# A change to a kernel

A Trainium2 kernel in Tile. Each change is traced through the code before it is run; then its result is given, and at the end why.

## The inputs

From the reference program:

~~~python
D_MODEL = 1024
BATCH = 1
SEQ = 256
DEPTH = 2
POOL_WIDTH = 512
POOL_WINDOWS = (2, 4, 8, 16)
POOL_GROUPS = len(POOL_WINDOWS)
POOL_GROUP_DIM = POOL_WIDTH // POOL_GROUPS
GLA_HEADS = 4
GLA_DK = 64
GLA_DV = 128
GLA_KEY_WIDTH = GLA_HEADS * GLA_DK
GLA_VAL_WIDTH = GLA_HEADS * GLA_DV
GLA_GATE_RANK = 16
GLA_GATE_TAU = 16.0
GLA_CHUNK = 64
MLA_HEADS = 8
MLA_Q_RANK = 384
MLA_KV_RANK = 256
MLA_NOPE = 64
MLA_ROPE = 32
MLA_V = 64
MLA_QK = MLA_NOPE + MLA_ROPE
MLA_VAL_WIDTH = MLA_HEADS * MLA_V
ROPE_BASE = 10000.0
Q_BLOCK = 128
N_BRANCH = 3
D_FF = -(-8 * D_MODEL // (3 * 256)) * 256
EPS = 1e-6
IN_SIZES = (POOL_WIDTH, GLA_KEY_WIDTH, GLA_KEY_WIDTH, GLA_VAL_WIDTH, GLA_VAL_WIDTH, GLA_GATE_RANK,
            MLA_Q_RANK, MLA_KV_RANK, MLA_ROPE, N_BRANCH * D_MODEL)
IN_WIDTH = sum(IN_SIZES)
IN_OFFSETS = tuple(int(v) for v in np.cumsum(IN_SIZES)[:-1])
kernel_name = "hybrid_pool_gla_mla_sandwich"
_drawn_inputs = setup_inputs
def setup_inputs(seed: int = 0) -> dict:
    key = jax.random.key(seed)
    ks = jax.random.split(key, 24)
    f32 = jnp.float32
    def dense(k, shape, fan_in):
        return jax.random.normal(k, shape, f32) * (fan_in ** -0.5)
    def gain(k, shape):
        return 1.0 + 0.02 * jax.random.normal(k, shape, f32)
    x = jax.random.normal(ks[0], (BATCH, SEQ, D_MODEL), f32)
    offsets = jax.random.randint(ks[1], (BATCH, 1), 0, 4096, dtype=jnp.int32)
    positions = offsets + jnp.arange(SEQ, dtype=jnp.int32)[None, :]
    return {
        "x": x,
        "positions": positions,
        "norm_pre_mix": gain(ks[2], (DEPTH, D_MODEL)),
        "norm_post_mix": gain(ks[3], (DEPTH, D_MODEL)),
        "norm_pre_ffn": gain(ks[4], (DEPTH, D_MODEL)),
        "norm_post_ffn": gain(ks[5], (DEPTH, D_MODEL)),
        "w_in": dense(ks[6], (DEPTH, D_MODEL, IN_WIDTH), D_MODEL),
        "w_pool": dense(ks[7], (DEPTH, POOL_GROUPS, POOL_GROUP_DIM, POOL_GROUP_DIM), POOL_GROUP_DIM),
        "pool_scale": gain(ks[8], (DEPTH, POOL_WIDTH)),
        "w_a": dense(ks[9], (DEPTH, POOL_WIDTH, D_MODEL), POOL_WIDTH),
        "w_gla_a2": dense(ks[10], (DEPTH, GLA_GATE_RANK, GLA_KEY_WIDTH), GLA_GATE_RANK),
        "b_gla_a": 0.1 * jax.random.normal(ks[11], (DEPTH, GLA_KEY_WIDTH), f32),
        "gla_norm": gain(ks[12], (DEPTH, GLA_VAL_WIDTH)),
        "w_b": dense(ks[13], (DEPTH, GLA_VAL_WIDTH, D_MODEL), GLA_VAL_WIDTH),
        "mla_q_norm": gain(ks[14], (DEPTH, MLA_Q_RANK)),
        "w_mla_uq": dense(ks[15], (DEPTH, MLA_Q_RANK, MLA_HEADS * MLA_QK), MLA_Q_RANK),
        "mla_kv_norm": gain(ks[16], (DEPTH, MLA_KV_RANK)),
        "w_mla_ukv": dense(ks[17], (DEPTH, MLA_KV_RANK, MLA_HEADS * (MLA_NOPE + MLA_V)), MLA_KV_RANK),
        "w_c": dense(ks[18], (DEPTH, MLA_VAL_WIDTH, D_MODEL), MLA_VAL_WIDTH),
        "w_o": dense(ks[19], (DEPTH, D_MODEL, D_MODEL), D_MODEL),
        "w_ffn_gu": dense(ks[20], (DEPTH, D_MODEL, 2 * D_FF), D_MODEL),
        "w_ffn_down": dense(ks[21], (DEPTH, D_FF, D_MODEL), D_FF),
    }
def setup_inputs(seed=0):
    import zlib
    import numpy as np
    out = dict(_drawn_inputs(seed))
    spreads = {}
    factors = {'norm_post_ffn': 3.187,
     'pool_scale': 10.543,
     'gla_norm': 14.198,
     'mla_q_norm': 8.0,
     'mla_kv_norm': 8.0}
    for name, (base, spread) in spreads.items():
        noise = np.random.default_rng([zlib.crc32(name.encode()), seed]).standard_normal(out[name].shape)
        drawn = base * np.exp(spread * noise) if base else spread * noise
        out[name] = __import__('jax').numpy.asarray(drawn.astype(out[name].dtype))
    for name, factor in factors.items():
        out[name] = (out[name] * factor).astype(out[name].dtype)
    return out
~~~

## The kernel

This version passes the check below. Parts that the changes do not touch are left out, as marked.

~~~python
import math
from contextlib import ExitStack
import numpy as np
import concourse.bass as bass
import concourse.tile as tile
from concourse import mybir
from concourse.masks import make_identity
from concourse._compat import with_exitstack
F32 = mybir.dt.float32
F32R = mybir.dt.float32r
I32 = mybir.dt.int32
BF16 = mybir.dt.bfloat16
AF = mybir.ActivationFunctionType
ALU = mybir.AluOpType
AX = mybir.AxisListType
P = 128
D = 1024
T = 256
NT = T // P
DEPTH = 2
KC = D // P
W_POOL = (2, 4, 8, 16)
GH, GDK, GDV, GR = 4, 64, 128, 16
CH = 64
QR, KVR = 384, 256
MH, NOPE, ROPE, MV = 8, 64, 32, 64
QK = NOPE + ROPE
DFF = 2816
FB = DFF // 256
FK = DFF // P
EPS = 1e-6
TAU = 16.0
C1 = QR + KVR + ROPE + GR
BIG = -3.0e38
NXB = 2
SLIP = (12, 15)
WARM = 16
XAT = [1, 3]
G_U, G_QK, G_V, G_R, G_A, G_C, G_B = 0, 1, 2, 3, 4, 6, 8
def _bits(x, n):
    e = math.frexp(x)[1]
    q = 2.0 ** (e - n)
    return math.floor(x / q) * q
def _parts(x, n, m):
    out = []
    for _ in range(m):
        p = _bits(x, n)
        out.append(p)
        x -= p
    return out
@with_exitstack
def hybrid_trunk(ctx, tc, x_in, xT_in, pos, invf, gcol, gains, small, wc1, wp, wuq, wukv, wabc, wo, wgu, wdn, out):
    nc = tc.nc
    const = ctx.enter_context(tc.tile_pool(name="const", bufs=1))
    act = ctx.enter_context(tc.tile_pool(name="act", bufs=1))
    wpool = ctx.enter_context(tc.tile_pool(name="w", bufs=1))
    stat = ctx.enter_context(tc.tile_pool(name="stat", bufs=2))
    mm = ctx.enter_context(tc.tile_pool(name="mm", bufs=4, space=bass.MemoryType.PSUM))
    sm = ctx.enter_context(tc.tile_pool(name="sm", bufs=4, space=bass.MemoryType.PSUM))
    def order(a, b):
        tc.add_manual_dep(b.ins, a.ins.name, mybir.DependencyInfo(mybir.DependencyClass.NoSync, mybir.DependencyReason.DATA),
                          reason="issue order")
    def bank(name):
        return mm.tile([P, 512], F32, tag="mm", name=name)
    def sbank(name):
        return sm.tile([P, 512], F32, tag="sm", name=name)
    loads = []
    def small_load(behind, out, in_):
        order(behind, nc.sync.dma_start(out=out, in_=in_))
    def unit(src, n, where=None, made=None, parts=1, eng=nc.vector):
        raw = wpool.tile([P, 1024], F32, tag="raw", name="raw", bufs=4)
        cut = [slice(k * n // parts, (k + 1) * n // parts) for k in range(parts)]
        for s in cut:
            loads.append(nc.sync.dma_start(out=raw[:, s], in_=src[:, s]))
        if where is None:
            hi = wpool.tile([P, 1024], F32R, tag="whi", name="whi", bufs=7)
            lo = wpool.tile([P, 1024], F32R, tag="wlo", name="wlo", bufs=7)
        else:
            pool, th, bh, tl, bl = where
            hi = pool.tile([P, 1024], F32R, tag=th, name="vhi", bufs=bh)
            lo = pool.tile([P, 1024], F32R, tag=tl, name="vlo", bufs=bl)
# ... lines 82 to 87 left out
    def mm3(ps, xh, xl, wh, wl, start, stop):
        nc.tensor.matmul(ps, lhsT=xh, rhs=wh, start=start, stop=False)
        nc.tensor.matmul(ps, lhsT=xl, rhs=wh, start=False, stop=False)
        nc.tensor.matmul(ps, lhsT=xh, rhs=wl, start=False, stop=stop)
    def group(src, nu, xT, name, late=0, units=None, where=None, made=None, run=None):
        ps = [bank(f"{name}{t}") for t in range(NT)]
        held = []
        for i in range(nu):
# ... lines 96 to 100 left out
            if i < nu - late:
                i, hi, lo = held.pop()
                for j in range(2):
                    kc = 2 * i + j
                    for t in range(NT):
                        xh, xl = xT(t, kc)
                        s = slice(512 * j, 512 * j + 512)
                        mm3(ps[t], xh, xl, hi[:, s], lo[:, s], kc == 0, kc == 2 * nu - 1)
        turns = [(t, q) for t in range(NT) for q in range(0, len(held), 2)]
        for t, q in turns:
            todo = [(2 * i + j, hi[:, 512 * j:512 * j + 512], lo[:, 512 * j:512 * j + 512])
                    for i, hi, lo in held[q:q + 2] for j in range(2)]
            for kc, wh, wl in todo:
                xh, _ = xT(t, kc)
                nc.tensor.matmul(ps[t], lhsT=xh, rhs=wh, start=kc == 0, stop=False)
                i = nc.tensor.matmul(ps[t], lhsT=xh, rhs=wl, start=False, stop=False)
                if run is not None and t == 0:
                    run.append(i)
            for kc, wh, wl in todo:
                _, xl = xT(t, kc)
                i = nc.tensor.matmul(ps[t], lhsT=xl, rhs=wh, start=False, stop=kc == 2 * nu - 1)
                if run is not None and t == 0:
                    run.append(i)
        return ps
    def slip_in(run, fed):
        for f, at in zip(fed, SLIP):
            order(f[1], run[at])
    def group_t(src, nu, xT, name):
        ps = [bank(f"{name}{b}") for b in range(2)]
        for i in range(nu):
            hi, lo = unit(src(i), 1024)
            for j in range(2):
                kc = 2 * i + j
                xh, xl = xT(kc)
                for c in range(4):
                    o = ps[c // 2][:, (c % 2) * T:(c % 2 + 1) * T]
                    s = slice(512 * j + c * P, 512 * j + (c + 1) * P)
                    for n, (a, b) in enumerate(((hi, xh), (lo, xh), (hi, xl))):
                        nc.tensor.matmul(o, lhsT=a[:, s], rhs=b, start=kc == 0 and c % 2 == 0 and n == 0,
                                         stop=kc == 2 * nu - 1 and c % 2 == 1 and n == 2, skip_group_check=True)
        return ps
    ident = const.tile([P, P], F32, name="ident")
    make_identity(nc, ident)
    warm = act.tile([P, 512], BF16, tag="junk", name="warm", bufs=1)
    nc.vector.memset(warm, 0.0)
    table = const.tile([P, 1], F32, name="table")
    nc.scalar.copy(out=table, in_=warm[:, :1])
    wps = sbank("warm")
    def warm_up(n):
        for _ in range(n):
            nc.tensor.matmul(wps[:, :T], lhsT=warm[:, :P], rhs=warm[:, :T], start=True, stop=True)
    warm_up(WARM)
    x = [act.tile([P, D], F32, tag=f"x{t}", name=f"x{t}") for t in range(NT)]
    gc0 = const.tile([P, KC], F32, name="gc0")
    half = const.tile([P, 8], F32, name="half")
    nc.gpsimd.memset(half, -0.5)
    causal = const.tile([P, 2 * P], F32, name="causal")
    nc.gpsimd.memset(causal, 0.0)
    nc.gpsimd.affine_select(out=causal[:, P:], in_=causal[:, P:], pattern=[[-1, P]], compare_op=ALU.is_ge,
                            fill=BIG, base=0, channel_multiplier=1)
    keep = const.tile([P, P], F32, name="keep")
    nc.gpsimd.memset(keep, 1.0)
    nc.gpsimd.affine_select(out=keep, in_=keep, pattern=[[1, P]], compare_op=ALU.is_ge,
                            fill=0.0, base=0, channel_multiplier=-1)
    nc.gpsimd.affine_select(out=keep[:, CH:], in_=keep[:, CH:], pattern=[[0, P - CH]], compare_op=ALU.is_ge,
                            fill=0.0, base=-CH, channel_multiplier=1)
    ones = const.tile([P, P], F32, name="ones")
    nc.gpsimd.memset(ones, 1.0)
    rcnt = const.tile([P, 4, 16], F32, name="rcnt")
    for g, w in enumerate(W_POOL):
        for t in range(16):
            if t < w - 1 or t == 0:
                nc.gpsimd.memset(rcnt[:, g, t:t + 1], 1.0 / (t + 1))
        nc.gpsimd.memset(rcnt[:, g, w - 1:], 1.0 / w)
    def pow_half(out_, in_, n):
        nc.gpsimd.tensor_tensor(out=out_, in0=in_, in1=half[:, :n], op=ALU.pow)
    def evac_split(hi, lo, src, scale=None):
        if scale is None:
            a = nc.scalar.copy(out=hi, in_=src)
            b = nc.vector.tensor_sub(out=lo, in0=src, in1=hi.bitcast(F32))
        else:
            a = nc.scalar.mul(out=hi, in_=src, mul=scale)
            b = nc.vector.scalar_tensor_tensor(out=lo, in0=src, scalar=scale, in1=hi.bitcast(F32),
                                               op0=ALU.mult, op1=ALU.subtract)
        return a, b
    def feed(src, hi, lo, t, h, scale=None):
        ps = sbank("tp")
        for j in range(4):
            tp = nc.tensor.transpose(out=ps[:, j * P:(j + 1) * P], in_=src[:, j * P:(j + 1) * P], identity=ident)
        o = (slice(None), slice(4 * h, 4 * h + 4), slice(t * P, (t + 1) * P))
        p3 = ps.rearrange("p (a b) -> p a b", a=4)
        hi_op, lo_op = evac_split(hi[o], lo[o], p3, scale)
        return p3, tp, hi_op, lo_op
    def new_hT():
        return (act.tile([P, KC, T], F32R, tag="hTh", name="hTh"), act.tile([P, KC, T], F32R, tag="hTl", name="hTl"))
    def token_scale(t, behind=None):
        st = stat.tile([P, 4], F32, tag="st", name="pst", bufs=2)
        junk = act.tile([P, 512], BF16, tag="junk", name="junk", bufs=1)
        for h in range(2):
            sq = nc.scalar.activation(out=junk, in_=x[t][:, 512 * h:512 * h + 512], func=AF.Square, scale=1.0 / 32.0,
                                      accum_out=st[:, h:h + 1])
            if behind is not None:
                order(behind, sq)
        nc.vector.tensor_scalar(out=st[:, 2:3], in0=st[:, 0:1], scalar1=st[:, 1:2], scalar2=EPS, op0=ALU.add, op1=ALU.add)
        r = stat.tile([P, 2], F32, tag=f"rs{t}", name=f"rs{t}", bufs=2)
        pow_half(r[:, 0:1], st[:, 2:3], 1)
        nc.vector.tensor_scalar(out=r[:, 1:2], in0=r[:, 0:1], scalar1=0.5, scalar2=None, op0=ALU.mult)
        return r
    def across(R, t, r):
        ps = sbank("R")
        nc.tensor.transpose(out=ps[:, :P], in_=r[:, 0:1].to_broadcast([P, P]), identity=ident)
        nc.vector.tensor_copy(out=R[:, t * P:(t + 1) * P], in_=ps[:, :P])
    def square_sum(st, h, ps):
        junk = act.tile([P, 512], BF16, tag="junk", name="junk2", bufs=1)
        return nc.scalar.activation(out=junk, in_=ps, func=AF.Square, scale=1.0 / 32.0, accum_out=st[:, h:h + 1])
    def boundary(ps, gpost, gnext, hT, after=None):
        def gained(t, h):
            o = act.tile([P, 512], F32, tag="xg", name="og", bufs=3)
            return o, nc.vector.tensor_mul(out=o, in0=ps[h][t], in1=gpost[:, 512 * h:512 * h + 512])
        sts, ogs, sqs, fed = [], [], [], []
        for t in range(NT):
            st = stat.tile([P, 4], F32, tag="qst", name="qst", bufs=2)
            square_sum(st, 0, ps[0][t])
            sts.append(st)
            ogs.append([gained(t, 0)[0]])
        for t in range(NT):
            st = sts[t]
            with tc.high_priority():
# ... lines 229 to 236 left out
                for h in range(2):
                    s = slice(512 * h, 512 * h + 512)
                    og = ogs[t][h]
                    n = 256 if gnext is None and h else 512
                    for o in range(0, 512, n):
                        so = slice(512 * h + o, 512 * h + o + n)
                        xn = nc.vector.scalar_tensor_tensor(out=x[t][:, so], in0=og[:, o:o + n], scalar=st[:, 3:4], in1=x[t][:, so],
                                                            op0=ALU.mult, op1=ALU.add)
# ... lines 245 to 256 left out
    def gain_tile(l, k):
        g = act.tile([P, D], F32, tag="gain", name=f"gain{k}", bufs=2)
        small_load(loads[-1], g, gains[l, k * D:(k + 1) * D].partition_broadcast(P))
        return g
    Rm = act.tile([P, T], F32, tag="R", name="Rm", bufs=1)
# ... lines 262 to 264 left out
    def feed_x(i):
        xr = act.tile([P, 2, T], F32, tag="xg", name="xr", bufs=3)
        nc.sync.dma_start(out=xr, in_=xT_in[:, 2 * i:2 * i + 2])
        return [evac_split(hT[0][:, 2 * i + j], hT[1][:, 2 * i + j], xr[:, j], gc0[:, 2 * i + j:2 * i + j + 1]) for j in range(2)]
# ... lines 269 to 276 left out
    cosb = const.tile([P, NT, ROPE // 2], F32, name="cosb")
    sins = const.tile([P, NT, ROPE], F32, name="sins")
    def rope_tables():
        with tc.tile_pool(name="rope", bufs=1) as rp:
            pi_ = rp.tile([P, NT], I32, name="posi")
            small_load(loads[-1], pi_, pos)
            fr = rp.tile([P, 16], F32, name="fr")
            small_load(loads[-1], fr, invf)
            pf = rp.tile([P, NT], F32, name="posf")
            nc.vector.tensor_copy(out=pf, in_=pi_)
            ang = rp.tile([P, NT, 16], F32, name="ang")
# ... lines 288 to 290 left out
            k1 = rp.tile([P, 32], F32, name="k1")
            k2 = rp.tile([P, 32], F32, name="k2")
            magic = 1.5 * 2.0 ** 23
            two_pi = 2.0 * math.pi
            def turns(k, step):
                nc.vector.tensor_scalar(out=k, in0=ang, scalar1=1.0 / step, scalar2=None, op0=ALU.mult)
                nc.vector.tensor_scalar(out=k, in0=k, scalar1=magic, scalar2=None, op0=ALU.add)
                nc.vector.tensor_scalar(out=k, in0=k, scalar1=-magic, scalar2=None, op0=ALU.add)
            def less(k, c):
                nc.vector.scalar_tensor_tensor(out=ang, in0=k, scalar=-c, in1=ang, op0=ALU.mult, op1=ALU.add)
# ... lines 301 to 316 left out
    for l in range(DEPTH):
        with tc.tile_pool(name=f"mix{l}", bufs=1) as mx:
            hh, hl = hT
            def hx(t, kc):
                return hh[:, kc, t * P:(t + 1) * P], hl[:, kc, t * P:(t + 1) * P]
            def hxt(kc):
                return hh[:, kc], hl[:, kc]
            def proj(g, name, late=0, units=None, run=None):
                return group(lambda i: wp[l, g, i], 4, hx, name, late, units, run=run)
# ... lines 326 to 329 left out
            pq = [bank(f"cq{t}") for t in range(NT)]
            pk = [sbank(f"ck{t}") for t in range(NT)]
            for kc in range(KC):
                hi, lo = unit(wc1[l, kc], C1)
# ... lines 334 to 348 left out
            v = mx.tile([P, NT, 512], F32, tag="t4", name="v", bufs=4)
# ... lines 350 to 353 left out
            g_sub = mx.tile([P, QR + KVR + 512], F32, tag="gsub", name="gsub")
            small_load(behind, out=g_sub, in_=gains[l, 4 * D:].partition_broadcast(P))
            g_q, g_kv, g_gla = g_sub[:, :QR], g_sub[:, QR:QR + KVR], g_sub[:, QR + KVR:]
            wsm = mx.tile([P, 776], F32, tag="wsm", name="wsm")
            small_load(behind, out=wsm, in_=small[l])
            with tc.high_priority():
                cc = []
                for t in range(NT):
                    c = mx.tile([P, C1], F32, tag="gm", name=f"cc{t}", bufs=4)
# ... lines 363 to 365 left out
                cTh = mx.tile([P, 5, T], F32R, tag="pa", name="cTh")
                cTl = mx.tile([P, 5, T], F32R, tag="pb", name="cTl")
                krr = []
                for t in range(NT):
                    c = cc[t]
                    st = stat.tile([P, 6], F32, tag="cst", name="cst")
                    junk = act.tile([P, 512], BF16, tag="junk", name="junk3", bufs=1)
# ... lines 373 to 380 left out
                    kr = mx.tile([P, 2, ROPE], F32, tag=f"kr{t}", name=f"kr{t}")
# ... lines 382 to 385 left out
                    for a in range(2):
                        nc.gpsimd.tensor_mul(out=k0[:, a], in0=src[:, a], in1=cosb[:, t])
                        nc.gpsimd.tensor_mul(out=k1_[:, a], in0=src[:, 1 - a], in1=sv[:, a])
                    nc.gpsimd.tensor_add(out=kr[:, 0], in0=kr[:, 0], in1=kr[:, 1])
                    krr.append(kr)
            pu = group_t(lambda i: wp[l, G_U, i], 4, hxt, "u")
            u = [mx.tile([P, 4, 16 + T], F32, tag="t4", name=f"u{i}", bufs=4) for i in range(3)]
            for i in range(3):
                nc.gpsimd.memset(u[i][:, :, :16], 0.0)
            uc = u[0][:, :, 16:]
            for b in range(2):
                nc.vector.tensor_mul(out=uc[:, 2 * b:2 * b + 2], in0=pu[b].rearrange("p (a t) -> p a t", a=2),
                                     in1=Rm[:, None, :].to_broadcast([P, 2, T]))
            for k in range(4):
                src, dst = (u[0], u[1]) if k == 0 else (u[2 - k % 2], u[1 + k % 2])
                d = 1 << k
                nc.vector.tensor_add(out=dst[:, k:, 16:], in0=src[:, k:, 16:], in1=src[:, k:, 16 - d:16 + T - d])
            for g, w in enumerate(W_POOL):
                a = u[1 + g % 2][:, g]
                fix = stat.tile([P, 16], F32, tag="fix", name="fix", bufs=2)
# ... lines 406 to 409 left out
            def gate(g, h, tag, name):
                ps = proj(g + h, f"{name}{h}")
                th = []
                with tc.high_priority():
                    for t in range(NT):
                        o = mx.tile([P, 512], F32, tag=tag, name=f"{name}{t}{h}", bufs=4)
                        nc.scalar.activation(out=o, in_=ps[t], func=AF.Tanh, scale=rh[t])
                        th.append(o)
                return th
            def branch(i, hi, lo, h, name, late=0):
                return group(lambda k: wabc[l, i, h, k], 2,
                             lambda t, kc: (hi[:, kc, t * P:(t + 1) * P], lo[:, kc, t * P:(t + 1) * P]), name, late)
            def merge(o, ps, m):
                with tc.high_priority():
                    nc.vector.scalar_tensor_tensor(out=o, in0=o, scalar=1.0, in1=ps, op0=ALU.add, op1=ALU.mult)
                    if m is not None:
                        nc.vector.tensor_add(out=m, in0=m, in1=o)
            m = [gate(G_A, 0, "gm", "gA")]
            with tc.high_priority():
                for t in range(NT):
                    pt = sbank("cT")
                    for j in range(4):
                        nc.tensor.transpose(out=pt[:, j * P:(j + 1) * P], in_=cc[t][:, j * P:(j + 1) * P], identity=ident)
                    p3 = pt.rearrange("p (a b) -> p a b", a=4)
                    ts_ = slice(t * P, (t + 1) * P)
                    nc.scalar.copy(out=cTh[:, :4, ts_], in_=p3)
                    nc.vector.tensor_sub(out=cTl[:, :4, ts_], in0=p3, in1=cTh[:, :4, ts_].bitcast(F32))
                pt = sbank("cT4")
                for t in range(NT):
                    nc.tensor.transpose(out=pt[:, t * P:(t + 1) * P], in_=cc[t][:, 4 * P:5 * P], identity=ident)
                evac_split(cTh[:, 4], cTl[:, 4], pt[:, :T])
            with tc.high_priority():
                pa1 = sbank("a1T")
                for t in range(NT):
                    nc.tensor.transpose(out=pa1[:GR, t * P:(t + 1) * P], in_=cc[t][:, C1 - GR:C1], identity=ident)
                stk = mx.tile([64 + GR, 2 * T], F32R, tag="g2", name="stk", bufs=5)
                a1s, wa2 = stk[:, :T], stk[:, T:]
                nc.gpsimd.memset(a1s.bitcast(F32), 0.0)
                nc.scalar.copy(out=a1s[:GR], in_=pa1[:GR, :T])
                nc.scalar.copy(out=a1s[32:32 + GR], in_=pa1[:GR, :T])
# ... lines 450 to 454 left out
            with tc.high_priority():
                qT = [mx.tile([QK, 4, T], F32, tag="b4", name=f"qT{g}", bufs=4) for g in range(2)]
                kT = [mx.tile([QK, 4, T], F32, tag="b4", name=f"kT{g}", bufs=4) for g in range(2)]
                def nope(dst, w, k0, nk, name):
                    for g in range(2):
                        ps = sbank(f"{name}{g}")
                        for kc in range(nk):
                            hi, lo = w[kc]
                            for j in range(2):
                                s = slice((2 * g + j) * P, (2 * g + j + 1) * P)
                                o = ps[:, j * T:(j + 1) * T]
                                xh, xl = cTh[:, k0 + kc], cTl[:, k0 + kc]
                                for n, (a, b) in enumerate(((hi, xh), (lo, xh), (hi, xl))):
                                    nc.tensor.matmul(o, lhsT=a[:, s], rhs=b, start=kc == 0 and j == 0 and n == 0,
                                                     stop=kc == nk - 1 and j == 1 and n == 2, skip_group_check=True)
                        p3 = ps.rearrange("p (j t) -> p j t", j=2)
                        d4 = dst[g].rearrange("p (j e) t -> p j e t", e=2)
# ... lines 472 to 474 left out
                qrt = mx.tile([P, NT, 512], F32, tag="t4", name="qrt", bufs=4)
                for t in range(NT):
                    ps = sbank(f"qr{t}")
                    for kc in range(3):
                        hi, lo = uq[kc]
                        ts_ = slice(t * P, (t + 1) * P)
                        mm3(ps[:, :T], cTh[:, kc, ts_], cTl[:, kc, ts_], hi[:, 512:768], lo[:, 512:768], kc == 0, kc == 2)
                    q4 = ps[:, :T].rearrange("p (h a f) -> p h a f", h=MH, a=2)
                    r0 = qrt[:, t]
                    ra = r0[:, :T].rearrange("p (h a f) -> p h a f", h=MH, a=2)
                    rb = r0[:, T:].rearrange("p (h a f) -> p h a f", h=MH, a=2)
                    cb = cosb[:, t:t + 1].to_broadcast([P, MH, 16])
                    for a in range(2):
                        nc.vector.tensor_mul(out=ra[:, :, a], in0=q4[:, :, a], in1=cb)
                        nc.vector.tensor_mul(out=rb[:, :, a], in0=q4[:, :, 1 - a],
                                             in1=sins[:, t:t + 1, 16 * a:16 * a + 16].to_broadcast([P, MH, 16]))
                    nc.gpsimd.tensor_add(out=r0[:, :T], in0=r0[:, :T], in1=r0[:, T:])
                    qr.append(r0)
                nope(qT, uq, 0, 3, "qn")
                nope(kT, ukv, 3, 2, "kn")
                mv = mx.tile([P, NT, 512], F32, tag="t4", name="mv", bufs=4)
                for t in range(NT):
                    ps = sbank(f"mv{t}")
                    for kc in range(2):
                        hi, lo = ukv[kc]
                        ts_ = slice(t * P, (t + 1) * P)
                        mm3(ps, cTh[:, 3 + kc, ts_], cTl[:, 3 + kc, ts_], hi[:, 512:], lo[:, 512:], kc == 0, kc == 1)
                    nc.scalar.copy(out=mv[:, t], in_=ps)
                for g in range(2):
                    ps = sbank(f"qrT{g}")
                    for t in range(NT):
                        nc.tensor.transpose(out=ps[:, t * P:(t + 1) * P], in_=qr[t][:, g * P:(g + 1) * P], identity=ident)
                    if g == 0:
                        for t in range(NT):
                            nc.tensor.transpose(out=ps[:ROPE, T + t * P:T + (t + 1) * P], in_=krr[t][:, 0], identity=ident)
                        krT = mx.tile([QK, T], F32, tag="k1", name="krT")
# ... lines 511 to 513 left out
                    for j in range(4):
                        nc.gpsimd.tensor_copy(out=kT[g][NOPE:, j], in_=krT[NOPE:])
            def yin():
                hi = mx.tile([P, 4, T], F32R, tag="yh", name="yh")
                lo = mx.tile([P, 4, T], F32R, tag="yl", name="yl")
                return hi, lo
            with tc.high_priority():
                ah, al = yin()
                for g2 in range(2):
                    ps = sbank(f"yp{g2}")
                    for j in range(2):
                        g = 2 * g2 + j
                        nc.tensor.matmul(ps[:, j * T:(j + 1) * T], lhsT=wsm[:, g * P:(g + 1) * P], rhs=uc[:, g],
                                         start=True, stop=True)
                    for j in range(2):
                        g = 2 * g2 + j
# ... lines 530 to 532 left out
                        nc.vector.scalar_tensor_tensor(out=al[:, g], in0=src, scalar=sc, in1=ah[:, g].bitcast(F32),
                                                       op0=ALU.mult, op1=ALU.subtract)
            pz = sbank("z")
            for b in range(2):
                nc.tensor.matmul(pz[:, b * T:(b + 1) * T], lhsT=wa2[:, b * P:(b + 1) * P], rhs=a1s,
                                 start=True, stop=True)
            z = mx.tile([P, 512], F32, tag="g2", name="z", bufs=5)
            az = mx.tile([P, 512], F32, tag="g2", name="az", bufs=5)
            cum = mx.tile([P, 512], F32, tag="g2", name="cum", bufs=5)
            for b in range(2):
                s = slice(b * T, (b + 1) * T)
                nc.scalar.activation(out=z[:, s], in_=pz[:, s], func=AF.Identity, bias=wsm[:, 772 + b:773 + b])
            nc.scalar.activation(out=az, in_=z, func=AF.Abs)
# ... lines 546 to 548 left out
            for c in range(8):
                s = slice(c * CH, (c + 1) * CH)
                nc.vector.tensor_tensor_scan(out=cum[:, s], data0=ones[:, :CH], data1=z[:, s], initial=0.0, op0=ALU.mult, op1=ALU.add)
            e1 = mx.tile([P, 512], F32, tag="g2", name="e1", bufs=5)
            e2 = mx.tile([P, 512], F32, tag="g2", name="e2", bufs=5)
            e3 = mx.tile([P, 512], F32, tag="g2", name="e3", bufs=5)
            dec = mx.tile([P, 8], F32, tag="dec", name="dec")
            cum3 = cum.rearrange("p (c s) -> p c s", s=CH)
            nc.scalar.activation(out=e1, in_=cum, func=AF.Exp, scale=1.0 / TAU)
            nc.scalar.activation(out=e2, in_=cum, func=AF.Exp, scale=-1.0 / TAU)
            nc.vector.tensor_sub(out=e3.rearrange("p (c s) -> p c s", s=CH),
                                 in0=cum3[:, :, CH - 1:CH].to_broadcast([P, 8, CH]), in1=cum3)
            nc.scalar.activation(out=e3, in_=e3, func=AF.Exp, scale=1.0 / TAU)
            nc.vector.tensor_copy(out=dec, in_=e1.rearrange("p (c s) -> p c s", s=CH)[:, :, CH - 1])
            m.append(gate(G_A, 1, "gm", "gA"))
            scale = QK ** -0.5
            def attend(g):
                pr = mx.tile([P, 4, 384], F32, tag="pa", name=f"pr{g}")
                st = stat.tile([P, 32], F32, tag="ast", name=f"ast{g}", bufs=2)
                s0 = sbank(f"s0{g}")
                for j in range(4):
                    nc.tensor.matmul(s0[:, j * P:(j + 1) * P], lhsT=qT[g][:, j, :P], rhs=kT[g][:, j, :P], start=True, stop=True)
                for j in range(4):
                    nc.vector.tensor_tensor_reduce(out=pr[:, j, :P], in0=s0[:, j * P:(j + 1) * P], in1=causal[:, P:],
                                                   scale=1.0, scalar=-3.4e38, op0=ALU.add, op1=ALU.max, accum_out=st[:, j:j + 1])
                for jj in range(2):
                    s1 = sbank(f"s1{g}{jj}")
                    for j in range(2):
                        h = 2 * jj + j
                        nc.tensor.matmul(s1[:, j * T:(j + 1) * T], lhsT=qT[g][:, h, P:], rhs=kT[g][:, h], start=True, stop=True)
                    for j in range(2):
                        h = 2 * jj + j
# ... lines 581 to 586 left out
                    nc.scalar.activation(out=s, in_=s, func=AF.Exp, scale=scale, bias=st[:, 8 + k:9 + k],
                                         accum_out=st[:, 16 + k:17 + k])
                nc.vector.reciprocal(out=st[:, 24:32], in_=st[:, 16:24])
                for k in range(8):
                    s = pr[:, k, :P] if k < 4 else pr[:, k - 4, P:]
                    nc.vector.tensor_scalar(out=s, in0=s, scalar1=st[:, 24 + k:25 + k], scalar2=None, op0=ALU.mult)
                pT = mx.tile([P, 4, 384], F32, tag="pb", name=f"pT{g}")
                for b in range(3):
                    ps = sbank(f"pT{g}{b}")
                    for j in range(4):
                        nc.tensor.transpose(out=ps[:, j * P:(j + 1) * P], in_=pr[:, j, b * P:(b + 1) * P], identity=ident)
                    o = pT[:, :, b * P:(b + 1) * P]
                    i_ = ps.rearrange("p (a b) -> p a b", a=4)
                    if b == 1:
                        nc.vector.tensor_copy(out=o, in_=i_)
                    else:
                        nc.scalar.copy(out=o, in_=i_)
                return pT
            def weigh(g, pT, ch, cl):
                for jj in range(2):
                    ps = sbank(f"o{g}{jj}")
                    for e in range(2):
                        j = 2 * jj + e
                        h = 4 * g + j
                        o = ps[MV * e:MV * (e + 1)]
                        nc.tensor.matmul(o[:, :T], lhsT=mv[:, 0, h * MV:(h + 1) * MV], rhs=pT[:, j, :T], start=True, stop=False)
                        nc.tensor.matmul(o[:, P:T], lhsT=mv[:, 1, h * MV:(h + 1) * MV], rhs=pT[:, j, T:], start=False, stop=True)
                    evac_split(ch[:, 2 * g + jj], cl[:, 2 * g + jj], ps[:, :T])
            with tc.high_priority():
                pT0 = attend(0)
            for h in range(2):
                ps = branch(0, ah, al, h, "ya")
                for t in range(NT):
                    merge(m[h][t], ps[t], None)
            with tc.high_priority():
                ch, cl = yin()
                weigh(0, pT0, ch, cl)
                pT1 = attend(1)
                weigh(1, pT1, ch, cl)
            with tc.high_priority():
                for e in (e1, e2, e3):
                    nc.vector.tensor_mul(out=e.rearrange("p (b t) -> p b t", b=2), in0=e.rearrange("p (b t) -> p b t", b=2),
                                         in1=Rm[:, None, :].to_broadcast([P, 2, T]))
            pqT, pkT = group_t(lambda i: wp[l, G_QK, i], 4, hxt, "qk")
            with tc.high_priority():
                nc.vector.scalar_tensor_tensor(out=e1, in0=pqT, scalar=GDK ** -0.5, in1=e1, op0=ALU.mult, op1=ALU.mult)
                nc.vector.tensor_mul(out=e2, in0=pkT, in1=e2)
                nc.vector.tensor_mul(out=e3, in0=pkT, in1=e3)
                qd = e1.rearrange("p (b t) -> p b t", b=2)
                ki = e2.rearrange("p (b t) -> p b t", b=2)
                ke = mx.tile([P, NT, T], F32, tag="b4", name="ke", bufs=4)
                pke = sbank("ke")
                for t in range(NT):
                    for b in range(2):
                        nc.tensor.transpose(out=pke[:, t * T + b * P:t * T + (b + 1) * P], in_=e3[:, b * T + t * P:b * T + (t + 1) * P],
                                            identity=ident)
                nc.scalar.copy(out=ke.rearrange("p t c -> p (t c)"), in_=pke)
                att = mx.tile([P, NT, GH, P], F32, tag="pa", name="att")
                attT = [att[:, t] for t in range(NT)]
                nc.gpsimd.memset(att, 0.0)
                for t in range(NT):
                    ps = [sbank(f"at{t}{e}") for e in range(2)]
                    for b in range(2):
                        for e in range(2):
                            nc.tensor.matmul(ps[e][:, b * P:(b + 1) * P], lhsT=ki[64 * e:64 * e + 64, b, t * P:(t + 1) * P],
                                             rhs=qd[64 * e:64 * e + 64, b, t * P:(t + 1) * P], start=True, stop=True)
                    for b in range(2):
                        for e in range(2):
                            nc.vector.copy_predicated(out=attT[t][:, 2 * b + e], mask=keep.bitcast(I32), data=ps[e][:, b * P:(b + 1) * P])
                St = mx.tile([P, 3, 2, P], F32, tag="b4", name="S", bufs=4)
                S = [St[:, c] for c in range(3)]
                for c in range(3):
                    t, r = c // 2, 64 * (c % 2)
                    ps = sbank(f"kv{c}")
                    for b in range(2):
                        for e in range(2):
                            h = 2 * b + e
                            nc.tensor.matmul(ps[64 * e:64 * e + 64, b * P:(b + 1) * P], lhsT=ke[r:r + 64, t, h * GDK:(h + 1) * GDK],
                                             rhs=v[r:r + 64, t, h * P:(h + 1) * P], start=True, stop=True)
                    for b in range(2):
                        for e in range(2):
                            rows = slice(64 * e, 64 * e + 64)
                            src = ps[rows, b * P:(b + 1) * P]
                            if c == 0:
                                nc.vector.tensor_copy(out=S[0][rows, b], in_=src)
                            else:
                                nc.vector.scalar_tensor_tensor(out=S[c][rows, b], in0=S[c - 1][rows, b],
                                                               scalar=dec[rows, 4 * b + c:4 * b + c + 1], in1=src,
                                                               op0=ALU.mult, op1=ALU.add)
            gc = [gate(G_C, h, "gt", "gC") for h in range(2)]
            for h in range(2):
                ps = branch(2, ch, cl, h, "yc")
                for t in range(NT):
                    merge(gc[h][t], ps[t], m[h][t])
            prr = proj(G_R, "r")
            with tc.high_priority():
                rg = mx.tile([P, NT, 512], F32, tag="t4", name="rg", bufs=4)
                for t in range(NT):
                    nc.scalar.activation(out=rg[:, t], in_=prr[t], func=AF.Tanh, scale=rh[t])
                    nc.vector.scalar_tensor_tensor(out=rg[:, t], in0=rg[:, t], scalar=1.0, in1=prr[t], op0=ALU.add, op1=ALU.mult)
                    nc.vector.scalar_tensor_tensor(out=rg[:, t], in0=rg[:, t], scalar=rh[t], in1=g_gla, op0=ALU.mult, op1=ALU.mult)
                bh, bl = yin()
                for t in range(NT):
                    on = mx.tile([P, 2, 512], F32, tag="b4", name=f"on{t}", bufs=4)
                    st = stat.tile([P, 12], F32, tag="gst", name=f"gst{t}", bufs=2)
                    po = [sbank(f"og{t}{e}") for e in range(2)]
                    for e in range(2):
                        for b in range(2):
                            h = 2 * b + e
                            o = po[e][:, b * P:(b + 1) * P]
                            nc.tensor.matmul(o, lhsT=attT[t][:, h], rhs=v[:, t, h * P:(h + 1) * P], start=b == 0, stop=False,
                                             skip_group_check=True)
                        for b in range(2):
                            for c in (1, 2, 3):
                                if c // 2 != t:
                                    continue
                                r = 64 * (c % 2)
                                nc.tensor.matmul(po[e][r:r + 64, b * P:(b + 1) * P],
                                                 lhsT=qd[64 * e:64 * e + 64, b, c * CH:(c + 1) * CH],
                                                 rhs=S[c - 1][64 * e:64 * e + 64, b], start=False, stop=b == 1 and c % 2 == 1,
                                                 skip_group_check=True)
                        for b in range(2):
                            h = 2 * b + e
                            nc.scalar.activation(out=on[:, 1, h * P:(h + 1) * P], in_=po[e][:, b * P:(b + 1) * P], func=AF.Square,
                                                 accum_out=st[:, h:h + 1])
                    nc.vector.tensor_scalar(out=st[:, 4:8], in0=st[:, 0:4], scalar1=1.0 / GDV, scalar2=EPS, op0=ALU.mult, op1=ALU.add)
                    pow_half(st[:, 8:12], st[:, 4:8], 4)
                    for h in range(GH):
                        nc.vector.scalar_tensor_tensor(out=on[:, 0, h * P:(h + 1) * P], in0=po[h % 2][:, (h // 2) * P:(h // 2 + 1) * P],
                                                       scalar=st[:, 8 + h:9 + h], in1=rg[:, t, h * P:(h + 1) * P],
                                                       op0=ALU.mult, op1=ALU.mult)
                    ps = sbank(f"oT{t}")
                    for j in range(4):
                        nc.tensor.transpose(out=ps[:, j * P:(j + 1) * P], in_=on[:, 0, j * P:(j + 1) * P], identity=ident)
                    o = (slice(None), slice(0, 4), slice(t * P, (t + 1) * P))
                    evac_split(bh[o], bl[o], ps.rearrange("p (a b) -> p a b", a=4))
            gb = [gate(G_B, h, "gt", "gB") for h in range(2)]
            mT = [[mx.tile([P, 4, T], F32R, tag="b4", name=f"mT{p}{h}", bufs=4) for h in range(2)] for p in range(2)]
            for h in range(2):
                ps = branch(1, bh, bl, h, "yb", late=2 * h)
                for t in range(NT):
                    merge(gb[h][t], ps[t], m[h][t])
                    with tc.high_priority():
                        pt = sbank("mt")
                        for j in range(4):
                            nc.tensor.transpose(out=pt[:, j * P:(j + 1) * P], in_=m[h][t][:, j * P:(j + 1) * P], identity=ident)
                        ts_ = slice(t * P, (t + 1) * P)
                        last = evac_split(mT[0][h][:, :, ts_], mT[1][h][:, :, ts_], pt.rearrange("p (a b) -> p a b", a=4), 0.5)
            def mx_(t, kc):
                ts_ = slice(t * P, (t + 1) * P)
                return mT[0][kc // 4][:, kc % 4, ts_], mT[1][kc // 4][:, kc % 4, ts_]
            g_post, g_ff = gain_tile(l, 1), gain_tile(l, 2)
# ... lines 739 to 744 left out
        with tc.tile_pool(name=f"ffn{l}", bufs=1) as fx:
            hT = new_hT()
            rsc = {}
            Rf = act.tile([P, T], F32, tag="R", name="Rf", bufs=1)
            nh = [fx.tile([P, 4, T], F32R, tag="nh", name=f"nh{h}", bufs=4) for h in range(2)]
            nl = [fx.tile([P, 4, T], F32R, tag="nl", name=f"nl{h}", bufs=4) for h in range(2)]
            def normed(t, r, p3):
                rsc[t] = r
                across(Rf, t, r)
                ts_ = slice(t * P, (t + 1) * P)
                for h in range(2):
                    n = fx.tile([P, 4, P], F32, tag="n", name="n", bufs=4)
                    nc.scalar.copy(out=n, in_=p3[h])
                    nc.vector.tensor_mul(out=n, in0=n, in1=Rf[:, None, ts_].to_broadcast([P, 4, P]))
                    evac_split(nh[h][:, :, ts_], nl[h][:, :, ts_], n)
            fed = boundary(po, g_post, g_ff, hT, normed)
            fh = fx.tile([P, FK, T], F32R, tag="fh", name="fh")
            fl = fx.tile([P, FK, T], F32R, tag="fl", name="fl")
            def hx2(t, kc):
                return hT[0][:, kc, t * P:(t + 1) * P], hT[1][:, kc, t * P:(t + 1) * P]
            for b in range(FB):
                s = slice(2 * b, 2 * b + 2)
                if b < NXB:
                    run = []
# ... lines 769 to 771 left out
                    for t in range(NT):
                        sg = fx.tile([P, 512], F32, tag="sg", name="sg", bufs=3)
# ... lines 774 to 777 left out
                        nc.vector.scalar_tensor_tensor(out=sg[:, :T], in0=ps[t][:, T:], scalar=r, in1=sg[:, :T],
                                                       op0=ALU.mult, op1=ALU.mult)
                        pt = sbank("ft")
                        for j in range(2):
                            nc.tensor.transpose(out=pt[:, j * P:(j + 1) * P], in_=sg[:, j * P:(j + 1) * P], identity=ident)
                        o = (slice(None), s, slice(t * P, (t + 1) * P))
                        evac_split(fh[o], fl[o], pt[:, :T].rearrange("p (a b) -> p a b", a=2))
                else:
                    pg, pu = group_t(lambda i: wgu[l, b, i], 4, lambda kc: (nh[kc // 4][:, kc % 4], nl[kc // 4][:, kc % 4]), f"gw{b}")
                    sg = fx.tile([P, 512], F32, tag="sg", name="sg", bufs=3)
# ... lines 788 to 797 left out
            Rm = act.tile([P, T], F32, tag="R", name="Rm", bufs=1)
            def spread(t, r, p3):
                rsc[t] = r
                across(Rm, t, r)
            fed = boundary(pd, g_post, g_next, hT, spread if g_next is not None else None)
def _pairs(w):
    L, K, N = w.shape
    return np.ascontiguousarray(w.reshape(L, K // 256, 2, P, N // 512, 512).transpose(0, 4, 1, 3, 2, 5)).reshape(
        L, N // 512, K // 256, P, 1024)
def _layout(i):
    f = {k: np.asarray(v) for k, v in i.items()}
    L = DEPTH
# ... lines 810 to 847 left out
def kernel(**inputs):
# ... lines 849 to 852 left out
    for name, a in _layout(inputs).items():
        a = np.ascontiguousarray(a)
        arrays[f"in_{name}_dram"] = a
        args.append(nc.dram_tensor(f"in_{name}_dram", a.shape, mybir.dt.from_np(a.dtype), kind="ExternalInput").ap())
    args.append(nc.dram_tensor("out_0_dram", (T, D), F32, kind="ExternalOutput").ap())
    with tile.TileContext(nc, schedule_with_timeline_sim=True) as tc:
        hybrid_trunk(tc, *args)
    r = _run(nc, [arrays], core_ids=[0])
    return np.asarray(r.results[0]["out_0_dram"]).reshape(1, T, D)
~~~

## The check

Each version is built for the chip and then run in the instruction-level simulator with its race detector on. The run must end, and the outputs must be finite and agree with the reference within bounds. A version can fail by a data race, a semaphore race, a deadlock, NaN or inf, wrong values, a read of memory that it has not written, or a refusal by the build. The simulator fills memory that was never written with NaN and refuses most reads of bytes that still belong to an earlier tile. Tile gives a tile its slot at its first write; tiles of one tag take their slots in the order in which the code first writes them, while other ready work may be reordered; a deadlock over slots is found when the kernel is built.

## Change 1, to the kernel above

~~~diff
--- before.py
+++ after.py
@@ -162,8 +162,6 @@
     nc.gpsimd.memset(keep, 1.0)
     nc.gpsimd.affine_select(out=keep, in_=keep, pattern=[[1, P]], compare_op=ALU.is_ge,
                             fill=0.0, base=0, channel_multiplier=-1)
-    nc.gpsimd.affine_select(out=keep[:, CH:], in_=keep[:, CH:], pattern=[[0, P - CH]], compare_op=ALU.is_ge,
-                            fill=0.0, base=-CH, channel_multiplier=1)
     ones = const.tile([P, P], F32, name="ones")
     nc.gpsimd.memset(ones, 1.0)
     rcnt = const.tile([P, 4, 16], F32, name="rcnt")
@@ -644,15 +642,20 @@
                 att = mx.tile([P, NT, GH, P], F32, tag="pa", name="att")
                 attT = [att[:, t] for t in range(NT)]
                 nc.gpsimd.memset(att, 0.0)
-                for t in range(NT):
-                    ps = [sbank(f"at{t}{e}") for e in range(2)]
-                    for b in range(2):
-                        for e in range(2):
-                            nc.tensor.matmul(ps[e][:, b * P:(b + 1) * P], lhsT=ki[64 * e:64 * e + 64, b, t * P:(t + 1) * P],
-                                             rhs=qd[64 * e:64 * e + 64, b, t * P:(t + 1) * P], start=True, stop=True)
-                    for b in range(2):
-                        for e in range(2):
-                            nc.vector.copy_predicated(out=attT[t][:, 2 * b + e], mask=keep.bitcast(I32), data=ps[e][:, b * P:(b + 1) * P])
+                ps = sbank("at")
+                ps5 = ps.rearrange("p (t h s) -> p t h s", t=NT, h=GH)
+                for t in range(NT):
+                    for h in range(GH):
+                        for c in range(2):
+                            b, e = h // 2, h % 2
+                            rows = slice(64 * e, 64 * e + 64)
+                            s = slice(t * P + c * CH, t * P + (c + 1) * CH)
+                            nc.tensor.matmul(ps5[c * CH:(c + 1) * CH, t, h], lhsT=ki[rows, b, s], rhs=qd[rows, b, s],
+                                             start=True, stop=True)
+                    for c in range(2):
+                        s = slice(c * CH, (c + 1) * CH)
+                        nc.vector.copy_predicated(out=attT[t][s, :, s], mask=keep[s, None, s].to_broadcast([CH, GH, CH]).bitcast(I32),
+                                                  data=ps5[s, t])
                 St = mx.tile([P, 3, 2, P], F32, tag="b4", name="S", bufs=4)
                 S = [St[:, c] for c in range(3)]
                 for c in range(3):
~~~

### Trace

1. The diff, hunk by hunk.
- Hunk 1 removes the second `affine_select` on `keep[:, CH:]`. It touches only `keep`.
- Hunk 2 replaces four PSUM tiles `at{t}{e}` with one tile `ps = sbank("at")` (pool `sm`, tag `sm`, 4 slots), viewed as `ps5` of shape [128, 2, 4, 64]. Sixteen matmuls of 64 rows, 64 output partitions and 64 columns replace eight larger ones. Four `copy_predicated` with a broadcast mask replace eight. Names read: `ki`, `qd`, `keep`; written: `ps5`, `attT`.

2. Hunk 1: does the mask change where it is still read? The first select, `pattern=[[1, P]]`, `channel_multiplier=-1`, `is_ge`, keeps 1.0 where column − partition ≥ 0. The removed select kept entries of columns 64..127 only where partition − 64 ≥ 0, so it zeroed rows 0..63 × columns 64..127. The new reads are `keep[s, None, s]` with s = 0:64 or 64:128, the two diagonal blocks. Block (0:64, 0:64) was outside the removed select's slice. Block (64:128, 64:128) satisfied partition ≥ 64 and was left alone. The mask values in use are unchanged. The removed GpSimd instruction carried only a dependency on `keep`; the memset and first select still write all of it. In the printed lines `keep` has no other reader.

3. Hunk 2, indices of `ps5`. 512 = 2 × 4 × 64, so (t, h) starts at column 256t + 64h.
- t=0, h=0, c=0: b=0, e=0, rows 0:64, tokens 0:64, output partitions 0:64, columns 0:64.
- t=0, h=0, c=1: rows 0:64, tokens 64:128, partitions 64:128, columns 0:64.
- t=0, h=1, c=0: b=0, e=1, rows 64:128, tokens 0:64, partitions 0:64, columns 64:128.
- t=0, h=2, c=0: b=1, e=0, rows 0:64, partitions 0:64, columns 128:192.
- t=1, h=0, c=1: tokens 192:256, partitions 64:128, columns 256:320.
- t=1, h=3, c=1: b=1, e=1, rows 64:128, tokens 192:256, partitions 64:128, columns 448:512.
All indices lie inside their tiles: `ki` and `qd` are [128, 2, 256] views. The sixteen outputs cover the 128 × 512 bank once each.

4. Is the arithmetic the same? The old code wrote head `2 * b + e` from rows `64 * e`, block b; the new `b, e = h // 2, h % 2` inverts that mapping. The output `ki.T @ qd` has key tokens on partitions and query tokens on columns, restricted to one chunk of 64. The copy goes to `attT[t][s, :, s]`, the diagonal block of each head. The off-diagonal blocks stay at zero from `nc.gpsimd.memset(att, 0.0)`: the old mask zeroed the upper one by the removed select and the lower one by causality. The intended values agree with the old version.

5. Written-bits: does one `start=True` spoil a neighbour? The Trainium skill, "PSUM — Partial Sum Buffer", states that a first matmul clears the bits, not the data, over the bank and the quadrants it writes. Every matmul here has `start=True, stop=True` and nothing accumulates, so earlier results survive and each output is overwritten whole. No group is left open.

6. Shapes and legality of the copy. Output [64, 4, 64] with steps 128 and 1, mask [64, 4, 64] with step 0 in the middle dimension, data `ps5[s, t]` [64, 4, 64]. One tensor input comes from PSUM, the mask from SBUF; VectorE may read both. All three start at partition 0 for c=0 and at 64 for c=1. Every byte of `ps5[s, t]` is written by the eight matmuls of trip t before the copy in program order. How the builder treats a broadcast predicate followed by `.bitcast(I32)`, the Trainium skill does not say; float32 and int32 have the same width, so the pattern keeps its counts. This remains a minor risk of refusal.

7. VectorE reads against TensorE writes in the one bank. For t=0 the copies read columns 0:256 while the t=1 matmuls write columns 256:512 of the same tile, on the same quadrants. Tile serialises any same-bank pair of two different engines within one tensor, so the t=1 matmuls wait for the t=0 copies. That costs overlap and creates no race. No cycle forms: the copies depend on the memset, `keep` and the t=0 matmuls only.

8. Neighbours on TensorE: do two row tiles now share a bank? The operands start at SBUF partition `64 * e`, and the Trainium skill, "TensorE: Matmul & The Clock Gate", states that the row tile position follows from where `lhsT` and `rhs` start, and that matmuls in distinct row groups run concurrently, starting a few nanoseconds apart. So e=0 is row tile 0 and e=1 is row tile 64. The old code kept them apart: `ps = [sbank(f"at{t}{e}") for e in range(2)]` gave each e its own tile, hence its own bank. The new code sends both to `ps5`.

9. Follow the sequence for t=0. Matmul 1 (h=0, c=0): row tile 0, quadrants 0–1. Matmul 2 (h=0, c=1): row tile 0, quadrants 2–3. Matmul 3 (h=1, c=0): row tile 64, quadrants 0–1, same bank. Matmul 4 (h=1, c=1): row tile 64, quadrants 2–3. Matmuls 1 and 2 differ only in column tile, which is allowed. Matmuls 1 and 3 write the same bank and quadrants from different row tiles, as do 2 and 4, and then 3 and 5 at the change from h=1 to h=2. The same PSUM page states that different row tiles may not access one bank at the same time, that software must synchronise them, that a different address in the same bank and quadrant still collides, and that such writes raised the collision error at four or more fp32 columns. These outputs have 64 columns.

10. Does any line order them? Tile gives two TensorE instructions queue order only, which does not suffice across row tiles. Matmuls start and complete in program order, but that does not make matmul 3 wait for matmul 1 to finish: matmul 2, between them, occupies another tile of the array and overlaps both. The outputs are disjoint, so no data dependency exists. No `order(...)` appears in the block, and that helper adds a `NoSync` edge only. The pair is unsynchronised, first at l=0, t=0, h=0 to h=1: a PSUM bank conflict.

11. Slots. The `sm` tag now takes one tile here instead of four, so pressure falls. The tile is released after the last copy; `kv0`..`kv2` follow with free slots or wait on earlier releases that do not depend on them. SBUF use is unchanged. `att` under tag `pa` is first written by the memset as before. The bodies of `attend`, `unit` and `group` are partly left out and are not touched by this change.

12. Weighing. Mask, indices, coverage, written-bits and slots close. The fault is in steps 8 to 10: writes from row tiles 0 and 64 into one bank and quadrant with no semaphore between them, present on every schedule. A refusal at build, either of the broadcast predicate or of this bank sharing, would come earlier but rests on no printed line. The forecast is a PSUM bank conflict reported as a data race in the first layer's `at` matmuls.

Verdict before the run: it fails with a data race (chance of passing: 10 in 100).

### Result

The version failed with a data race.

~~~text
PsumBankConflict: PSUM bank conflict (core 0): PE WRITE(at_1433) and the earlier PE WRITE(at_1433) both use PSUM bank 6, partitions 0-31, and nothing orders them: the earlier instruction is PE instruction #699 and engine PE is only synchronized with PE instructions through #684. PSUM collision: two Tensor Engine matmuls from different row tiles (stationary operands at SBUF partitions 0 and 64, tiling mode 64x64) write the same PSUM bank quadrant (partitions 0-63 and 0-63) without ordering. The PE array runs different row tiles of one tiling mode concurrently; on trn2 this is NRT error 1004 (PSUM_COLLISION) at 4 or more fp32 columns per matmul and silently wrong sums at 1-2 columns.
Prior Instruction I-1434 :  PE Matmult out=[dt.float32@at_1433_set:[[512, 64], [1, 64]]] in=[dt.float32@e1_983_set:[[512, 64], [1, 64]], dt.float32@e2_984_set:[[512, 64], [1, 64]]] start_tensor_calc=True stop_tensor_calc=True tile_size=(64, 64) tile_position=(0, 0) 
Current Instruction I-1436 :  PE Matmult out=[dt.float32@at_1433_set+64:[[512, 64], [1, 64]]] in=[dt.float32@e1_983_set+32768:[[512, 64], [1, 64]], dt.float32@e2_984_set+32768:[[512, 64], [1, 64]]] start_tensor_calc=True stop_tensor_calc=True tile_size=(64, 64) tile_position=(64, 0) 
~~~

## Trying a fix

Steps 8 to 10 found this fault: I-1434 (h=0, position (0, 0)) and I-1436 (h=1, position (64, 0)) write `at_1433`, bank 6, unordered. A repair can give each row tile `e` its own bank; two `sbank` tiles do so and keep the 64-token blocks.

~~~diff
--- before.py
+++ after.py
@@ -643,6 +643,7 @@
                 attT = [att[:, t] for t in range(NT)]
                 nc.gpsimd.memset(att, 0.0)
-                ps = sbank("at")
-                ps5 = ps.rearrange("p (t h s) -> p t h s", t=NT, h=GH)
+                ps = [sbank(f"at{e}") for e in range(2)]
+                ps3 = [ps[e][:, :T].rearrange("p (a s) -> p a s", a=2 * NT) for e in range(2)]
+                att4 = att.rearrange("p t h s -> p (t h) s").rearrange("p (a e) s -> p a e s", e=2)
                 for t in range(NT):
                     for h in range(GH):
@@ -651,10 +652,11 @@
                             rows = slice(64 * e, 64 * e + 64)
                             s = slice(t * P + c * CH, t * P + (c + 1) * CH)
-                            nc.tensor.matmul(ps5[c * CH:(c + 1) * CH, t, h], lhsT=ki[rows, b, s], rhs=qd[rows, b, s],
+                            nc.tensor.matmul(ps3[e][c * CH:(c + 1) * CH, 2 * t + b], lhsT=ki[rows, b, s], rhs=qd[rows, b, s],
                                              start=True, stop=True)
+                for e in range(2):
                     for c in range(2):
                         s = slice(c * CH, (c + 1) * CH)
-                        nc.vector.copy_predicated(out=attT[t][s, :, s], mask=keep[s, None, s].to_broadcast([CH, GH, CH]).bitcast(I32),
-                                                  data=ps5[s, t])
+                        nc.vector.copy_predicated(out=att4[s, :, e, s], mask=keep[s, None, s].to_broadcast([CH, 2 * NT, CH]).bitcast(I32),
+                                                  data=ps3[e][s])
                 St = mx.tile([P, 3, 2, P], F32, tag="b4", name="S", bufs=4)
                 S = [St[:, c] for c in range(3)]
~~~

Each bank now receives only one row tile, so its writes differ at most in column tile. Index 2t+b with e maps to flat head 4t+2b+e, and the copies stay four of [64, 4, 64]. Two `sm` slots are taken, below the four of the starting kernel. The new risks are the chained view of `att` and the broadcast mask, whose values the run had likely not reached; both look small. Chance of passing: 88 in 100.

The patched version passed the check.

The run confirms that two banks, one per row tile, pass the check with the 64-token blocks kept; the patched version was not run on a chip. The patch cures the fault. It gives up a second `sm` slot and the copies of the first trip before the matmuls of the second: each copy now spans both `t`. No other printed place needs mending. Hunk 1 was not tested alone.

## Why change 1 failed

The rule that decides the case stands in the Trainium skill, "PSUM — Partial Sum Buffer": different row tiles must not write one bank and quadrant unsynchronised. Before the change, `sbank(f"at{t}{e}")` protected these lines with one bank per `e`.

A chip would be harmed: page and message give error 1004 at four or more fp32 columns, and these outputs have 64 (not run on a chip).

The trace in hindsight. Steps 8 to 10 decided it, and they hold.

The doubt of step 6, a guess about the builder, is settled: the build accepted the broadcast mask with `.bitcast(I32)`, and it did not refuse the shared bank either (step 12). The patched version, with hunk 1 and the same diagonal-block scheme, supports steps 2, 4 and 5 in the simulator. Step 2 rested on `keep` having no reader in the left-out lines. The trace named no second fault, and the run of the patched version showed none.

To carry over. When a change packs several PSUM tiles into one bank, list for each matmul the start partition of `lhsT` and `rhs` and the quadrants written: two different row tiles of one tiling mode that write the same bank and quadrant can collide even at disjoint columns when nothing but queue order on TensorE stands between them.
